# A change to a kernel

A Trainium2 kernel in Tile. Each change is traced through the code before it is run; then its result is given, and at the end why.

## The inputs

From the reference program:

~~~python
D_MODEL = 1024
BATCH = 1
SEQ = 1024
DEPTH = 1
N_META = 16
D_CONV = D_MODEL
CONV_WIDTH = 31
HG_HEADS = 8
HG_DK = 128
HG_DV = D_MODEL // HG_HEADS
D_HK = HG_HEADS * HG_DK
D_HV = HG_HEADS * HG_DV
CHUNK = 64
EPS = 1e-6
SPLIT_SIZES = (D_CONV, D_CONV, D_CONV, D_HK, D_HK, D_HV, D_HV, D_MODEL, D_MODEL)
D_IN = D_CONV * 3 + D_HK * 2 + D_HV * 2 + D_MODEL * 2
_first_inputs = first_inputs
_narrow_inputs = first_inputs
LEFT_CHUNKS = 8
BAND = (LEFT_CHUNKS + 1) * CHUNK
ATT_HEAD_DIM = 64
ATT_HEADS = D_MODEL // 128
ATT_WIDTH = ATT_HEADS * ATT_HEAD_DIM
REL_CLIP = 128
CONV_CH = D_MODEL // 4
CONV_K = 3
SG_WIDTH = D_MODEL // 4
SG_GROUPS = 4
SG_GROUP_DIM = SG_WIDTH // SG_GROUPS
SG_BLOCK = 128
GROUP_DIM = 64
MIX_WIDTH = ATT_WIDTH + CONV_CH + SG_WIDTH
N_GROUPS = MIX_WIDTH // GROUP_DIM
IN_WIDTH = 3 * ATT_WIDTH + 3 * CONV_CH + 2 * SG_WIDTH
D_FF = 4 * D_MODEL
_first_inputs_2 = second_inputs
_narrow_inputs_2 = second_inputs
D_MIX = D_MODEL
OFF_Q = 0
def setup_inputs(seed=0):
    out = dict(first_inputs(seed))
    for name, value in second_inputs(seed + 1).items():
        if name != "x":
            out[name + "_2"] = value
    for name, value in third_inputs(seed + 2).items():
        if name != "x":
            out[name + "_3"] = value
    return out
def setup_inputs(seed=0):
    import zlib
    import numpy as np
    out = dict(_drawn_inputs(seed))
    spreads = {}
    factors = {'rel_bias_2': 2.765}
    for name, (base, spread) in spreads.items():
        noise = np.random.default_rng([zlib.crc32(name.encode()), seed]).standard_normal(out[name].shape)
        drawn = base * np.exp(spread * noise) if base else spread * noise
        out[name] = __import__('jax').numpy.asarray(drawn.astype(out[name].dtype))
    for name, factor in factors.items():
        out[name] = (out[name] * factor).astype(out[name].dtype)
    return out
~~~

## The kernel

This version passes the check below. Parts that the changes do not touch are left out, as marked.

~~~python
from contextlib import ExitStack
import numpy as np
import concourse.bass as bass
from concourse import mybir
F32 = mybir.dt.float32
F32R = mybir.dt.float32r
I32 = mybir.dt.int32
AF = mybir.ActivationFunctionType
ALU = mybir.AluOpType
AX = mybir.AxisListType
PSUM = bass.MemoryType.PSUM
DRAM = bass.MemoryType.DRAM
T = 1024
NM = 16
TM = T + NM
KT = 8
OPS = ("P1", "P2", "P5", "P6", "P7", "P4", "P3")
HALF = 512
XA = NM + HALF
SLOT = 4 * (14 + TM)
WN = 8 * 264
WSPLIT = 4
ALPHA = 2.0 ** 0.25
T2 = ((0, HALF), (HALF, HALF))
NEG = -1e30
VEC_SIZES = (
# ... lines 27 to 31 left out
VECS = {}
NV = 0
# ... lines 34 to 36 left out
class Body:
    def __init__(self, ctx, tc, ins, out):
# ... lines 39 to 41 left out
        self.const = e(tc.tile_pool(name="const", bufs=1))
        self.wp = e(tc.tile_pool(name="wp", bufs=2))
        self.hs = e(tc.tile_pool(name="hs", bufs=8))
        self.dr = e(tc.tile_pool(name="dr", bufs=1, space=DRAM))
        self.psd = e(tc.tile_pool(name="psd", bufs=4, space=PSUM))
        self.pss = e(tc.tile_pool(name="pss", bufs=4, space=PSUM))
        self.wk = e(tc.tile_pool(name="wk", bufs=2))
        nc = self.nc
        c = self.const
        self.vecs = c.tile([128, NV], F32, name="vecs")
        nc.sync.dma_start(out=self.vecs, in_=self.i["vecs"])
        self.ones = c.tile([128, 128], F32, name="ones")
        nc.vector.memset(self.ones, 1.0)
        self.eps6 = c.tile([128, 1], F32, name="eps6")
        nc.vector.memset(self.eps6, 1e-6)
        self.eps5 = c.tile([128, 1], F32, name="eps5")
        nc.vector.memset(self.eps5, 1e-5)
        self.one1 = c.tile([128, 1], F32, name="one1")
        nc.vector.memset(self.one1, 1.0)
    def phase(self, name, bufs=2):
        self.end_phase()
        self.ph = ExitStack()
        self.pw = self.ph.enter_context(self.tc.tile_pool(name="pw" + name, bufs=bufs))
        return self.pw
    def end_phase(self):
        if getattr(self, "ph", None) is not None:
            self.ph.close()
        self.ph = None
    def hp(self):
        return self.tc.high_priority(3000)
    def vec(self, name, j=None, n=1):
        o, k = VECS[name]
        if j is None:
            return self.vecs[:, o:o + k]
        return self.vecs[:, o + j:o + j + n]
    def slot(self, shape, dt=F32, name="slot"):
        return self.hs.tile(shape, dt, tag="slot", name=name)
    def halves(self, name, dt=F32):
        return [self.slot([128, KT, HALF], dt, name=f"{name}{j}") for j in range(2)]
    def weights(self, aps):
        self.wq = list(aps)
        self.wready = []
        self.wnext()
    def wnext(self):
        if not self.wq:
            return
        ap = self.wq.pop(0)
        nc = self.nc
        n = ap.shape[-1]
        with self.tc.high_priority(400):
            raw = self.wp.tile([128, WN], F32, tag="wraw", name="wraw", bufs=1)[:, :n]
            nc.sync.dma_start(out=raw, in_=ap)
            hi = self.wp.tile([128, WN], F32R, tag="whi", name="whi")[:, :n]
            lo = self.wp.tile([128, WN], F32R, tag="wlo", name="wlo")[:, :n]
            for o in range(0, n, n // WSPLIT):
                c = slice(o, o + n // WSPLIT)
                self.split(raw[:, c], hi[:, c], lo[:, c])
        self.wready.append((hi, lo))
    def wget(self, ahead=True):
        if not self.wready:
            self.wnext()
        r = self.wready.pop(0)
        if ahead:
            self.wnext()
        return r
    def split(self, src, hi, lo):
        self.nc.scalar.copy(out=hi, in_=src)
        self.nc.vector.tensor_tensor(out=lo, in0=src, in1=hi.bitcast(F32), op=ALU.subtract)
    def mm3(self, ps, w, x, first, last):
        mm = self.nc.tensor.matmul
        mm(ps, w[0], x[0], start=first, stop=False)
        mm(ps, w[0], x[1], start=False, stop=False)
        mm(ps, w[1], x[0], start=False, stop=last)
    def psum_d(self):
        return self.psd.tile([128, 512], F32, tag="d", name="psd")
    def psum_s(self):
        return self.pss.tile([128, 512], F32, tag="s", name="pss")
    def dense(self, w, f, x, t0=0, n=HALF, kt=KT, ks=None):
        ps = self.psum_d()[:, :n]
        v = [a.rearrange("p (f k c) -> p f k c", k=kt, c=128) for a in w]
        ks = list(ks or range(kt))
        for k in ks:
            y = x(k) if callable(x) else [a[:, k] for a in x]
            self.mm3(ps, [a[:, f, k] for a in v], [a[:, t0:t0 + n] for a in y], k == ks[0], k == ks[-1])
        return ps
    def dense_tok(self, w, x, t0, n=128):
        nf = w[0].shape[-1] // 8
        ps = self.psum_d()[:n, :nf]
        if nf == 256:
            v = [a.rearrange("p (f k c) -> p k f c", k=KT, c=128) for a in w]
        else:
            v = [a.rearrange("p (k c) -> p k c", k=KT) for a in w]
        for k in range(KT):
            self.mm3(ps, [a[:, k, t0:t0 + n] for a in x], [a[:, k] for a in v], k == 0, k == KT - 1)
        return ps
    def colsum(self, src, lhsT=None):
        ps = self.psum_s()[:, :src.shape[-1]]
        self.nc.tensor.matmul(ps, self.ones if lhsT is None else lhsT, src, start=True, stop=True)
        return ps
    def rstd(self, dst, src, scale, eps):
        self.nc.scalar.activation(out=dst, in_=src, func=AF.Sqrt, scale=scale, bias=eps[:dst.shape[0]])
        self.nc.vector.reciprocal(out=dst, in_=dst)
        return dst
    def t(self, tag="t", n=512, dt=F32):
        return self.wk.tile([128, XA], dt, tag=tag, name=tag, bufs=1 if tag == "acc" else 2)[:, :n]
    def p(self, tag, n=TM, **kw):
        return self.pw.tile([128, n], F32, tag=tag, name=tag, **kw)
    def squares(self, c, scale=None):
        V, S = self.nc.vector, self.nc.scalar
        acc = None
        for k in range(KT):
            sq = self.t("acc" if k == 0 else "t")
            kw = {} if scale is None else {"scale": scale[:, k:k + 1]}
            S.activation(out=sq, in_=c(k) if callable(c) else c[:, k], func=AF.Square, **kw)
            if k:
                V.tensor_tensor(out=acc, in0=acc, in1=sq, op=ALU.add)
            else:
                acc = sq
        return acc
    def columns(self, acc):
        n = acc.shape[-1] // 128
        ps = self.psum_s()[:, 0:n]
        for i in range(n):
            self.nc.tensor.matmul(ps[:, i:i + 1], acc[:, 128 * i:128 * i + 128], self.ones[:, 0:1], start=True, stop=True)
        return ps
    def row(self, col):
        n = col.shape[-1]
        ps = self.psum_s()[:, :128 * n]
        for i in range(n):
            self.nc.tensor.matmul(ps[:, 128 * i:128 * i + 128], col[:, i:i + 1].to_broadcast([128, 128]), self.ident,
                                  start=True, stop=True)
        return ps
    def head_wide(self, col):
        wide = self.t("r")
        self.nc.scalar.copy(out=wide.rearrange("p (m c) -> p m c", c=64), in_=col.unsqueeze(2).to_broadcast([128, 8, 64]))
        return wide
    def head_rows(self, wide):
        ps = self.psum_s()
        for m in range(4):
            c = slice(128 * m, 128 * m + 128)
            self.nc.tensor.matmul(ps[:, c], wide[:, c], self.ident, start=True, stop=True)
        return ps
    def col(self):
        return self.wk.tile([128, 4], F32, tag="col", name="col", bufs=8)
    def split_scaled(self, src, scale, hi, lo):
        self.nc.scalar.activation(out=hi, in_=src, func=AF.Copy, scale=scale)
        self.nc.vector.scalar_tensor_tensor(out=lo, in0=src, scalar=scale, in1=hi.bitcast(F32), op0=ALU.mult, op1=ALU.subtract)
    def layernorm_T(self, c, eps, tag="t"):
        V, S = self.nc.vector, self.nc.scalar
        acc = self.t("acc")
        V.tensor_tensor(out=acc, in0=c(0), in1=c(1), op=ALU.add)
        for k in range(2, KT):
            V.tensor_tensor(out=acc, in0=acc, in1=c(k), op=ALU.add)
        mu = self.col()
        S.activation(out=mu, in_=self.columns(acc), func=AF.Copy, scale=1.0 / 1024)
        mu = self.row(mu)
        acc = self.t("acc")
        for k in range(KT):
            V.tensor_tensor(out=c(k), in0=c(k), in1=mu, op=ALU.subtract)
            sq = acc if k == 0 else self.t(tag)
            S.activation(out=sq, in_=c(k), func=AF.Square)
            if k:
                V.tensor_tensor(out=acc, in0=acc, in1=sq, op=ALU.add)
        r = self.row(self.rstd(self.col(), self.columns(acc), 1.0 / 1024, eps))
        for k in range(KT):
            V.tensor_tensor(out=c(k), in0=c(k), in1=r, op=ALU.mult)
    def split_halves(self, src, name, shape=None):
        Y = []
        for hf in range(2):
            y = [self.slot([128, KT, HALF], F32R, name=f"{name}{hf}{j}") for j in range(2)]
            for k in range(KT):
                self.split(src(hf, k), y[0][:, k], y[1][:, k])
            Y.append(y)
        return Y
    def order(self):
        i = self.i
        W = i["w_in"]
# ... lines 219 to 228 left out
        W = i["w_in_2"]
# ... lines 230 to 236 left out
    def run(self):
        nc = self.nc
        self.weights(self.order())
        self.ident = self.const.tile([128, 128], F32, name="ident")
        nc.sync.dma_start(out=self.ident, in_=self.i["ident"])
        H = self.block1()
        self.block3(*self.block2(H))
        self.end_phase()
    def out_proj(self, Y, w_name, ks, res, alpha, post, start=None, each=None):
        V = self.nc.vector
        H, kept = [], {}
        for hf in range(2):
# ... lines 249 to 251 left out
            for p in (2, 3, 1, 0) if hf else range(4):
                w = kept[p] if p in kept else self.wget(hf == 1 or p < 3)
                if hf == 0 and p > 1:
                    kept[p] = w
                for j in range(2):
                    kt = 2 * p + j
                    xr = self.t("xr")
                    with self.hp():
                        self.nc.gpsimd.dma_start(out=xr, in_=res(hf, kt))
                    ps = self.dense(w, j, Y[hf], ks=ks)
                    with self.hp():
                        if alpha is None:
                            V.tensor_tensor(out=h[:, kt], in0=ps, in1=xr, op=ALU.add)
                        else:
                            V.scalar_tensor_tensor(out=h[:, kt], in0=xr, scalar=alpha, in1=ps, op0=ALU.mult, op1=ALU.add)
                    if each is not None:
                        each(hf, kt, h[:, kt])
                if hf == 1 and p == 2:
                    self.wnext()
            if post is not None:
                post(hf, h)
            H.append(h)
        return H
    def mlp_up(self, B, H, up, late=None):
        nc = self.nc
        V, S, PE = nc.vector, nc.scalar, nc.tensor
        self.phase("m", 4)
        hd = self.dr.tile([128, 4, 7, 4, HALF], F32, name="hd")
        def activate(dst, src=None):
            S.activation(out=dst, in_=dst if src is None else src, func=AF.Relu)
            S.activation(out=dst, in_=dst, func=AF.Square)
            return dst
        def store(p, name, src):
            nc.gpsimd.dma_start(out=hd[:, p // 4, OPS.index(name), p % 4], in_=src)
        def sums(p, b11, b12, b21, b22):
            t2, t3, t4 = (self.p("v", HALF) for _ in range(3))
            V.tensor_tensor(out=t3, in0=b22, in1=b12, op=ALU.subtract)
            V.tensor_tensor(out=b12, in0=b12, in1=b11, op=ALU.subtract)
            V.tensor_tensor(out=t2, in0=b22, in1=b12, op=ALU.subtract)
            V.tensor_tensor(out=t4, in0=b21, in1=t2, op=ALU.subtract)
            for name, x in (("P7", t3), ("P5", b12), ("P6", t2), ("P4", t4)):
                store(p, name, x)
        ws = [self.wget(), self.wget(False)]
        hid = {}
        for hf in range(2):
            if hf:
                (b11, b21), (b12, b22) = ([h[:, 4 * kh:4 * kh + 4] for kh in range(2)] for h in H)
                TT = [self.slot([128, 2, 4, HALF], F32R, name=f"T{j}") for j in range(1, 3)]
# ... lines 300 to 315 left out
            for p in range(2):
                for j in range(2):
                    ps = self.dense(ws[p], j, lambda k: [B[hf][k // 4][:, x, k % 4] for x in range(2)])
                    with self.hp():
                        h = hid[j, hf, p] = activate(self.t((("t", "r"), ("xr", "acc"))[hf][j]), ps)
                        if (j, hf) != (0, 1):
                            store(p, {(0, 0): "P1", (1, 0): "P2", (1, 1): "P3"}[j, hf], h)
                if hf:
                    sums(p, *(hid[j, x, p] for j in range(2) for x in range(2)))
        T1, T2, T3, T4 = TT
        (B11, B21), (B12, B22) = B
        moving = {"P1": B11, "P2": B21, "P3": B22, "P4": T4, "P5": T1, "P6": T2, "P7": T3}
        NS = 14
        seq = [(n, name) for n in range(NS) for name in OPS]
        st = [{} for _ in range(NS)]
        ring = []
        def load(n):
            if n < NS:
                raw = self.wp.tile([128, WN], F32, tag="wraw", name="wraw", bufs=1)[:, :2048]
                nc.sync.dma_start(out=raw, in_=self.i[up][2 + n])
                st[n]["A"] = {(f + 1, k + 1): raw[:, 1024 * f + 512 * k:1024 * f + 512 * k + 512] for f in range(2) for k in range(2)}
        def prepare(i):
            n, name = seq[i]
            z = st[n]
            if i % 2 == 0:
                tag = ("whi", "wlo")[i // 2 % 2]
                ring.append(self.wp.tile([128, WN], F32R, tag=tag, name=tag)[:, :2048].rearrange("p (o x c) -> p o x c", o=2, x=2))
            op = z[name] = ring[-1][:, i % 2]
            A = z["A"]
            def combine(key, x, y, o, dst=None):
                z[key] = self.p("s", HALF) if dst is None else dst
                V.tensor_tensor(out=z[key], in0=x, in1=y, op=o)
            if name == "P5":
                combine("S", A[2, 1], A[2, 2], ALU.add)
            elif name == "P6":
                combine("S", z["S"], A[1, 1], ALU.subtract, z["S"])
            elif name == "P7":
                combine("S3", A[1, 1], A[2, 1], ALU.subtract)
            elif name == "P3":
                combine("S4", A[1, 2], z["S"], ALU.subtract)
            src = {"P1": A[1, 1], "P2": A[1, 2], "P3": z.get("S4"), "P4": A[2, 2], "P5": z.get("S"), "P6": z.get("S"),
                   "P7": z.get("S3")}[name]
            self.split(src, op[:, 0], op[:, 1])
            if name == "P3":
                load(n + 1)
        def product(i):
            n, name = seq[i]
            z = st[n]
            ps = z["ps"] = self.psum_s() if i % 2 else self.psum_d()
            w, x = z[name], moving[name]
            for k in range(4):
                c = slice(128 * k, 128 * k + 128)
                self.mm3(ps, [w[:, y, c] for y in range(2)], [x[:, y, k] for y in range(2)], k == 0, k == 3)
            def add(dst, src, ps=ps):
                V.tensor_tensor(out=dst, in0=ps, in1=src, op=ALU.add)
                return dst
            with self.hp():
                if name == "P1":
                    z["P1s"] = self.t("r")
                    S.copy(out=z["P1s"], in_=ps)
                elif name == "P2":
                    z["B11"] = activate(add(self.t("t"), z["P1s"]))
                    store(n + 2, "P1", z["B11"])
                elif name == "P5":
                    z["P5s"] = ps
                elif name == "P6":
                    z["U2"] = add(self.t("xr"), z["P1s"])
                elif name == "P7":
                    z["U3"] = add(self.t("acc"), z["U2"])
                    add(z["U2"], z["U2"], z["P5s"])
                    z["B22"] = activate(add(self.t("r"), z["U3"], z["P5s"]))
                    store(n + 2, "P3", z["B22"])
                elif name == "P4":
                    z["B21"] = activate(add(z["U3"], z["U3"]))
                    store(n + 2, "P2", z["B21"])
                elif name == "P3":
                    z["B12"] = activate(add(z["U2"], z["U2"]))
            if name == "P3":
                sums(n + 2, z["B11"], z["B12"], z["B21"], z["B22"])
        AHEAD = 6
        load(0)
        for i in range(-AHEAD, len(seq)):
            if i + AHEAD < len(seq):
                with self.tc.high_priority(200):
                    prepare(i + AHEAD)
            if i >= 0:
                product(i)
        return hd
    def mlp_down(self, hd, res, alpha, down, done, tokens=False, step=None):
        nc = self.nc
        V, S = nc.vector, nc.scalar
        sums = [self.slot([128, 2, 4, HALF], name=f"sum{j}") for j in range(2)]
        u2, c11, c22, u3 = (x[:, j] for x in sums for j in range(2))
        saved = [self.slot([128, 2, 4 * HALF], name=f"S{j}") for j in range(2)]
        seq = [(name, c) for name in OPS for c in range(4)]
        blocks = {"P1": (0,), "P2": (1,), "P5": (2, 3), "P6": (0,), "P7": (0, 2), "P4": (3,), "P3": (1,)}
        A, ops, banks = {}, {}, {}
        def fetch(i):
            name, c = seq[i]
            A[i] = self.slot([128, 2, 4 * HALF], name="A")
            for j, x in enumerate(blocks[name]):
                nc.sync.dma_start(out=A[i][:, j], in_=down[c, x])
        def prepare(i):
            name, c = seq[i]
            raw = [self.p("v" if i % 2 else "s", HALF) for _ in range(4)]
            for k in range(4):
                nc.gpsimd.dma_start(out=raw[k], in_=hd[:, c, OPS.index(name), k])
            x = self.slot([128, 2, 4, HALF], F32R, name="Bx")
            w = [self.wp.tile([128, WN], F32R, tag=tag, name=tag)[:, :4 * HALF] for tag in ("whi", "wlo")]
            t = A.pop(i)
            s = saved[c // 2][:, c % 2]
            dst, a, b, o = {"P5": (s, t[:, 0], t[:, 1], ALU.add), "P6": (s, s, t[:, 0], ALU.subtract),
                            "P7": (t[:, 0], t[:, 0], t[:, 1], ALU.subtract), "P3": (t[:, 0], t[:, 0], s, ALU.subtract),
                            }.get(name, (t[:, 0], None, None, None))
            for k in range(4):
                u = slice(HALF * k, HALF * k + HALF)
                if a is not None:
                    V.tensor_tensor(out=dst[:, u], in0=a[:, u], in1=b[:, u], op=o)
                self.split(dst[:, u], w[0][:, u], w[1][:, u])
                self.split(raw[k], x[:, 0, k], x[:, 1, k])
            ops[i] = w, x
        def add(dst, x, y):
            V.tensor_tensor(out=dst, in0=x, in1=y, op=ALU.add)
        def residual(dst, src, hf, fh, m):
            i, j = (hf, fh) if tokens else (fh, hf)
            xr = self.t("xr")
            nc.gpsimd.dma_start(out=xr, in_=res[:, 4 * i + m, HALF * j:HALF * j + HALF])
            V.scalar_tensor_tensor(out=dst, in0=xr, scalar=alpha, in1=src, op0=ALU.mult, op1=ALU.add)
        def evacuate(name, m, ps):
            if name == "P1":
                S.copy(out=u2[:, m], in_=ps)
                residual(c11[:, m], ps, 0, 0, m)
            elif name == "P2":
                add(c11[:, m], ps, c11[:, m])
                done(0, 0, m, c11[:, m])
            elif name == "P5":
                S.copy(out=c22[:, m], in_=ps)
            elif name == "P6":
                add(u2[:, m], ps, u2[:, m])
            elif name == "P7":
                add(u3[:, m], ps, u2[:, m])
                add(u2[:, m], u2[:, m], c22[:, m])
                add(c22[:, m], c22[:, m], u3[:, m])
                residual(u3[:, m], u3[:, m], 0, 1, m)
                residual(c22[:, m], c22[:, m], 1, 1, m)
                residual(u2[:, m], u2[:, m], 1, 0, m)
                done(1, 1, m, c22[:, m])
            elif name == "P4":
                add(u3[:, m], ps, u3[:, m])
                done(0, 1, m, u3[:, m])
            elif name == "P3":
                add(u2[:, m], ps, u2[:, m])
                done(1, 0, m, u2[:, m])
        def product(i):
            name, c = seq[i]
            w, x = ops.pop(i)
            if c == 0:
                banks[name] = [(self.psum_s if OPS.index(name) % 2 else self.psum_d)() for _ in range(4)]
            if step is not None:
                step(name, c)
            for m in range(4):
                ps = banks[name][m]
                for k in range(4):
                    if tokens:
                        a = [x[:, y, k, 128 * m:128 * m + 128] for y in range(2)]
                        b = [y[:, HALF * k:HALF * k + HALF] for y in w]
                    else:
                        a = [y[:, HALF * k + 128 * m:HALF * k + 128 * m + 128] for y in w]
                        b = [x[:, y, k] for y in range(2)]
                    self.mm3(ps, a, b, c == 0 and k == 0, c == 3 and k == 3)
                if c == 3:
                    with self.hp():
                        evacuate(name, m, ps)
        fetch(0)
        fetch(1)
        for i in range(-1, len(seq)):
            if i + 1 < len(seq):
                with self.tc.high_priority(100):
                    prepare(i + 1)
                    if i + 3 < len(seq):
                        fetch(i + 3)
            if i >= 0:
                product(i)
        self.wnext()
        return [[c11, u3], [u2, c22]]
    def block1(self):
        nc, tc = self.nc, self.tc
        V, S = nc.vector, nc.scalar
        wk = self.phase("1", 4)
        HV = ((0, XA), (XA, HALF))
        X = []
        for hf, (t0, n) in enumerate(HV):
            xf = self.slot([128, KT, n], name="xf")
            for k in range(0, KT, 2):
                nc.sync.dma_start(out=xf[:, k:k + 2], in_=self.i["xT"][:, k:k + 2, t0:t0 + n])
            r = self.t("r", n)
            halves = [slice(u0, u0 + n // 2) for u0 in range(0, n, n // 2)]
            ps = [self.psum_s()[:, :n // 2] for u in halves]
            for k in range(KT):
                sq = self.p("A")[:, :n]
                S.activation(out=sq, in_=xf[:, k], func=AF.Square)
                for u, q in zip(halves, ps):
                    nc.tensor.matmul(q, self.ones, sq[:, u], start=k == 0, stop=k == KT - 1)
            for u, q in zip(halves, ps):
                self.rstd(r[:, u], q, 1.0 / 1024, self.eps6)
            x = [self.slot([128, KT, n], F32R, name=f"X{hf}{j}") for j in range(2)]
            for k in range(KT):
                V.scalar_tensor_tensor(out=xf[:, k], in0=xf[:, k], scalar=self.vec("norm_g", k), in1=r,
                                       op0=ALU.mult, op1=ALU.mult)
                self.split(xf[:, k], x[0][:, k], x[1][:, k])
            X.append(x)
        ALL = ((0, 0, 0, 264), (264, 0, 264, 264), (XA, 1, 0, HALF))
        NOM = ((0, 0, NM, HALF), (HALF, 1, 0, HALF))
        lb = self.const.tile([128, 4, 8], F32, name="lb")
        V.tensor_tensor(out=lb[:, 0], in0=self.vec("lb0"), in1=self.vec("lb1"), op=ALU.max)
        for j in range(2):
            V.tensor_tensor(out=lb[:, 1 + j], in0=self.vec(f"lb{j}"), in1=lb[:, 0], op=ALU.subtract)
            S.activation(out=lb[:, 1 + j], in_=lb[:, 1 + j], func=AF.Exp)
        V.tensor_tensor(out=lb[:, 2], in0=lb[:, 1], in1=lb[:, 2], op=ALU.add)
        V.reciprocal(out=lb[:, 2], in_=lb[:, 2])
        V.tensor_tensor(out=lb[:, 0], in0=lb[:, 1], in1=lb[:, 2], op=ALU.mult)
        V.tensor_scalar(out=lb[:, 3], in0=lb[:, 0], scalar1=-1.0, scalar2=1.0, op0=ALU.mult, op1=ALU.add)
        od = self.dr.tile([128, KT, T], F32, name="od")
        gates = [self.dr.tile([128, KT, T], F32, name=nm) for nm in ("mconv", "mrec")]
        CA = [self.slot([128, 4, 14 + TM], name=f"CA{j}") for j in range(2)]
        for j in range(2):
            nc.gpsimd.memset(CA[j][:, :, 0:14], 0.0)
        C = lambda hf, k: CA[k // 4][:, k % 4, HALF * hf:HALF * hf + HALF]
        sa = self.slot([128, 2304 + 1152 + 448 + 128], name="hgA")
# ... lines 545 to 554 left out
        for hp in range(4):
# ... lines 556 to 560 left out
            for j in range(2):
# ... lines 562 to 566 left out
                V.tensor_scalar(out=k, in0=f, scalar1=-1.0, scalar2=1.0, op0=ALU.mult, op1=ALU.add)
                ks.append(k)
            wq = self.wget()
            for j in range(2):
# ... lines 571 to 573 left out
            for m in range(9):
                hf, t0, n = (0, 0, NM) if m == 8 else (0, NM + 128 * m, 128) if m < 4 else (1, 128 * (m - 4), 128)
                S.copy(out=v[:n, m], in_=self.dense_tok(wi, X[hf], t0, n))
            for j in range(2):
                self.hgrn_head(2 * hp + j, fs[j], ks[j], qs[j], v[:, :, 128 * j:128 * j + 128], attn, masks, kT, st, ob, od)
            wb, wa = self.wget(), self.wget()
            for j in range(2):
# ... lines 581 to 590 left out
                with tc.high_priority(-100000):
                    for t0, n in T2:
                        c = self.t("acc")
                        S.activation(out=c, in_=a[:, t0:t0 + n], func=AF.Identity, scale=self.vec("conv_w", 31 * kt),
                                     bias=self.vec("conv_b", kt))
# ... lines 596 to 608 left out
        O = self.halves("O")
# ... lines 610 to 621 left out
        for hf in range(2):
            self.layernorm_T(lambda k: C(hf, k), self.eps6, "xr")
            for k in range(KT):
                S.activation(out=C(hf, k), in_=C(hf, k), func=AF.Silu, scale=self.vec("ln_g", k), bias=self.vec("ln_b", k))
        zd = self.dr.tile([128, KT, T], F32, name="zd")
# ... lines 627 to 635 left out
        def convolved():
            for hf in range(2):
                for k in range(KT):
                    g = self.t("r")
                    nc.gpsimd.dma_start(out=g, in_=zd[:, k, HALF * hf:HALF * hf + HALF])
                    c = C(hf, k)
                    V.tensor_tensor(out=c, in0=c, in1=g, op=ALU.mult)
        M = None
        for src, gate in ((lambda hf, k: O[hf][:, k], gates[1]), (C, gates[0])):
            Y = self.split_halves(src, "Y")
            first = M is None
            if first:
                M = self.halves("M")
                convolved()
            for p in range(4):
                w = self.wget()
                for j in range(2):
                    kt = 2 * p + j
                    for hf, (t0, n) in enumerate(T2):
                        g = self.t("xr")
                        with self.hp():
                            nc.gpsimd.dma_start(out=g, in_=gate[:, kt, t0:t0 + n])
# ... lines 658 to 663 left out
        Y = self.split_halves(lambda hf, k: M[hf][:, k], "Ym")
        self.end_phase()
        gg = self.const.tile([128, 8], F32, name="gg")
        V.tensor_tensor(out=gg, in0=self.vec("final_g"), in1=self.vec("mix_g"), op=ALU.mult)
        self.x2 = self.dr.tile([128, KT, T], F32, name="x2")
        self.N = []
        H = self.out_proj(Y, "w_out", range(KT), lambda hf, kt: self.i["xT"][:, kt, NM + HALF * hf:NM + HALF * hf + HALF], None, None,
                          lambda hf: self.N.append([self.slot([128, KT, HALF], F32R, name=f"N{hf}{j}") for j in range(2)]),
                          lambda hf, kt, h: self.split_scaled(h, gg[:, kt:kt + 1], self.N[hf][0][:, kt], self.N[hf][1][:, kt]))
        self.rc, self.rb = [], []
        for hf, h in enumerate(H):
# ... lines 675 to 679 left out
            V.tensor_tensor(out=r2, in0=r1, in1=r2, op=ALU.mult)
            self.rc.append(r2)
            rb = self.t("xr")
            S.copy(out=rb, in_=self.row(r2))
            self.rb.append(rb)
            rb = self.row(r1)
            for k in range(KT):
                V.scalar_tensor_tensor(out=h[:, k], in0=h[:, k], scalar=self.vec("final_g", k), in1=rb, op0=ALU.mult, op1=ALU.mult)
                nc.gpsimd.dma_start(out=self.x2[:, k, HALF * hf:HALF * hf + HALF], in_=h[:, k])
    def hgrn_head(self, h, f, k, q, v, attn, masks, kT, st, ob, od):
        nc = self.nc
        V, S, PE = nc.vector, nc.scalar, nc.tensor
        unit = lambda m: slice(NM + 128 * m, NM + 128 * m + 128)
        G, g0 = f, NM
        for lv in range(7):
            L = 1 << lv
# ... lines 696 to 709 left out
            V.tensor_tensor(out=kv, in0=kv, in1=gk[:, :, 1:2].to_broadcast([128, n2, L]), op=ALU.mult)
            G2 = self.t("xr", n2)
            V.tensor_tensor(out=G2, in0=gk[:, :, 0], in1=gk[:, :, 1], op=ALU.mult)
            G, g0 = G2, (NM // (2 * L) if o0 == 0 else 0)
        ps = self.psum_s()
        PE.transpose(ps[:NM, :128], k[:, 0:NM], self.ident)
        S.copy(out=kT[:NM, 8], in_=ps[:NM, :128])
        for b in range(2):
            ps = self.psum_s()
            for i in range(4):
                PE.transpose(ps[:, 128 * i:128 * i + 128], k[:, unit(4 * b + i)], self.ident)
            S.copy(out=kT[:, 4 * b:4 * b + 4], in_=ps)
        ps = self.psum_s()
        PE.matmul(ps[:, :128], kT[:NM, 8], v[:NM, 8], start=True, stop=True)
        S.copy(out=st[0], in_=ps[:, :128])
        for b in range(2):
            ps = self.psum_s()
# ... lines 727 to 733 left out
        for b in range(2):
# ... lines 735 to 742 left out
            o = ob[:, 512 * b:512 * b + 512]
            S.copy(out=o, in_=ps)
            sq = self.t("r")
            S.activation(out=sq, in_=ps, func=AF.Square)
# ... lines 747 to 749 left out
    def block2(self, _):
        nc, tc = self.nc, self.tc
        V, S, PE = nc.vector, nc.scalar, nc.tensor
        N = self.N
        wk = self.phase("2", 2)
        rb, rc = self.rb, self.rc
        sgw = self.t("acc").rearrange("p (g t) -> p g t", g=4)
        nc.sync.dma_start(out=sgw, in_=self.i["sg_w"])
        tril = wk.tile([128, 128], F32, name="tril", bufs=1)
        nc.sync.dma_start(out=tril, in_=self.i["tri"])
        V.tensor_tensor(out=sgw, in0=sgw, in1=tril.unsqueeze(1).to_broadcast([128, 4, 128]), op=ALU.mult)
        vt = self.slot([128, 8, 512], name="vt")
        ws = [self.wget(), self.wget()]
        for hf in range(2):
            for p in range(2):
                for m in range(4 * hf, 4 * hf + 4):
                    ps = self.dense_tok(ws[p], N[hf], 128 * (m % 4))
                    with self.hp():
                        S.copy(out=vt[:, m, 256 * p:256 * p + 256], in_=ps)
        for m in range(8):
            S.activation(out=vt[:, m], in_=vt[:, m], func=AF.Copy, scale=rc[m // 4][:, m % 4:m % 4 + 1])
        blk = wk.tile([128, 2], F32, name="blk", bufs=1)
# ... lines 772 to 776 left out
        def project(i):
            w = self.wget()
            for hf in range(2):
                for j in range(2):
                    ps = self.dense(w, j, N[hf])
                    hi, lo = (qk[i % 2][:, j, x, HALF * hf:HALF * hf + HALF] for x in range(2))
                    a = self.t("t")
                    V.scalar_tensor_tensor(out=a, in0=ps, scalar=0.125 if j == 0 else 1.0, in1=rb[hf], op0=ALU.mult, op1=ALU.mult)
                    self.split(a, hi, lo)
                    yield
# ... lines 787 to 806 left out
        def values(i, e, m, s):
# ... lines 808 to 811 left out
            for o in range(0, nk, 4):
                l = min(4, nk - o)
                ps = self.psum_s()
                for j in range(l):
                    PE.transpose(ps[:, 128 * j:128 * j + 128], s[:, 128 * (o + j):128 * (o + j) + 128], self.ident)
                (S.copy if m % 2 or o else V.tensor_copy)(out=pT[:, 128 * o:128 * (o + l)], in_=ps[:, :128 * l])
            if nk < 5:
                ps = self.psum_s()
            ps = ps[rows, 128:256]
            for j in range(nk):
                PE.matmul(ps, vt[:, m + 1 - nk + j, 64 * h:64 * h + 64], pT[:, 128 * j:128 * j + 128],
                          start=j == 0, stop=j == nk - 1)
            (V.tensor_copy if m % 2 else S.copy)(out=ya[rows, i, 128 * m:128 * m + 128], in_=ps)
        def normalise(i, ss):
            ps = self.psum_s()[:, 0:16]
# ... lines 827 to 844 left out
        for i in range(4):
# ... lines 846 to 849 left out
            for e in range(2):
                bias = self.p("bias", 640)
                nc.sync.dma_start(out=bias, in_=self.i["bias"][2 * i + e])
                for m in range(8):
# ... lines 854 to 858 left out
                    last = u
                    if e == 0 and m == 2 and i:
                        behind = normalise(i - 1, ss0)
                    if m % 3 == 2:
# ... lines 863 to 882 left out
        bs = wk.tile([128, 8, 6], F32, name="bs", bufs=1)
        mv = wk.tile([128, 8, 2], F32, name="mv", bufs=1)
# ... lines 885 to 898 left out
        gr = wk.tile([128, 8, 4], F32, name="gr", bufs=1)
# ... lines 900 to 934 left out
        Z = []
        for hf in range(2):
            z = [self.slot([128, KT, HALF], F32R, name=f"Z{hf}{j}") for j in range(2)]
            Z.append(z)
            for k in range(4):
                self.split(ya[:, k, HALF * hf:HALF * hf + HALF], z[0][:, k], z[1][:, k])
# ... lines 941 to 967 left out
        res = self.dr.tile([128, KT, T], F32, name="res")
        B = []
        def post(hf, h):
            r = self.row(self.rstd(self.col(), self.columns(self.squares(h)), 1.0 / 1024, self.eps6))
            B.append([self.slot([128, 2, 4, HALF], F32R, name=f"B{hf}{j}") for j in range(2)])
            for k in range(KT):
                V.scalar_tensor_tensor(out=h[:, k], in0=h[:, k], scalar=self.vec("mlp_g", k), in1=r, op0=ALU.mult, op1=ALU.mult)
                b = B[hf][k // 4]
                self.split(h[:, k], b[:, 0, k % 4], b[:, 1, k % 4])
        Hn = self.out_proj(Z, "w_out_2", (0, 1, 2, 3, 6, 7, 4, 5), lambda hf, kt: self.x2[:, kt, HALF * hf:HALF * hf + HALF], None, post,
                          each=lambda hf, kt, h: nc.gpsimd.dma_start(out=res[:, kt, HALF * hf:HALF * hf + HALF], in_=h))
        self.x3 = self.dr.tile([128, KT, T], F32, name="x3")
        g = self.vec("fin2_g")
        squares, tiles = {}, []
        def operand(hf, kt, h):
            if len(self.N) == hf:
                self.N.append([self.slot([128, KT, HALF], F32R, name=f"N{hf}{j}") for j in range(2)])
            self.split_scaled(h, g[:, kt:kt + 1], self.N[hf][0][:, kt], self.N[hf][1][:, kt])
        def done(hf, fh, m, h):
            first = hf not in squares
            if first:
                squares[hf] = self.t("r" if hf else "acc")
            sq = squares[hf] if first else self.t("t")
            S.activation(out=sq, in_=h, func=AF.Square)
            if not first:
                V.tensor_tensor(out=squares[hf], in0=squares[hf], in1=sq, op=ALU.add)
            if (hf, fh) == (1, 0):
                operand(hf, m, h)
            else:
                tiles.append((hf, 4 * fh + m, h))
        def step(name, c):
            if name == "P3" and c > 1:
                for x in tiles:
                    if x[0] == c - 2:
                        operand(*x)
        H = self.mlp_down(self.mlp_up(B, Hn, "w_up_2"), res, 1.0, self.i["w_down_2"], done, step=step)
        self.rc, self.rb = [], []
        def scale(hf):
            r = self.rstd(self.col(), self.columns(squares[hf]), 1.0 / 1024, self.eps6)
            rb = self.t("r")
            S.copy(out=rb, in_=self.row(r))
            self.rc.append(r)
            self.rb.append(rb)
        def store(hf):
            for k in range(KT):
                h = H[hf][k // 4][:, k % 4]
                V.scalar_tensor_tensor(out=h, in0=h, scalar=g[:, k:k + 1], in1=self.rb[hf], op0=ALU.mult, op1=ALU.mult)
            for k in range(0, KT, 4):
                nc.gpsimd.dma_start(out=self.x3[:, k:k + 4, HALF * hf:HALF * hf + HALF], in_=H[hf][k // 4])
        return scale, store
    def block3(self, scale, store):
        nc, tc = self.nc, self.tc
        V, S, PE = nc.vector, nc.scalar, nc.tensor
        X, rb, rc = self.N, self.rb, self.rc
        wk = self.phase("3", 2)
        one = lambda name, shape: wk.tile(shape, F32, name=name, bufs=1)
# ... lines 1024 to 1029 left out
        for hf in range(2):
            for m in range(4 * hf, 4 * hf + 4):
                ps = self.dense_tok(ws[0], X[hf], 128 * (m % 4))
                with self.hp():
                    S.copy(out=v1[:, m, 0:2, 0:128], in_=ps[:, 0:256].rearrange("p (h c) -> p h c", h=2))
                    V.tensor_copy(out=gt[:, m], in_=ps[:, 256:264])
            scale(hf)
            for m in range(4 * hf, 4 * hf + 4):
                ps = self.dense_tok(ws[1], X[hf], 128 * (m % 4))
                with self.hp():
                    S.copy(out=v1[:, m, 2:4, 0:128], in_=ps.rearrange("p (h c) -> p h c", h=2))
        for m in range(8):
            r = rc[m // 4][:, m % 4:m % 4 + 1]
            V.scalar_tensor_tensor(out=gt[:, m], in0=gt[:, m], scalar=r, in1=bg, op0=ALU.mult, op1=ALU.add)
            S.activation(out=v1[:, m, :, 0:128], in_=v1[:, m, :, 0:128], func=AF.Copy, scale=r)
        for hf in range(2):
# ... lines 1046 to 1052 left out
        V.tensor_scalar(out=c3(lf), in0=gt[:, :, 4:8], scalar1=-1.0, scalar2=None, op0=ALU.mult)
        V.tensor_tensor(out=c3(l2), in0=gt[:, :, 4:8], in1=c3(lf), op=ALU.min)
        S.activation(out=l2, in_=l2, func=AF.Exp)
        S.activation(out=l2, in_=l2, func=AF.Ln, bias=self.one1)
        V.tensor_scalar_min(out=c3(lf), in0=gt[:, :, 4:8], scalar1=0.0)
        V.tensor_tensor(out=lf, in0=lf, in1=l2, op=ALU.subtract)
        ps = self.psum_s()
        PE.matmul(ps[:, :32], tri, lf, start=True, stop=True)
        a, b = one("a", [128, 32]), one("b", [128, 32])
        S.copy(out=a, in_=ps[:, :32])
        V.tensor_tensor(out=c3(b), in0=gt[:, :, 0:4], in1=c3(a), op=ALU.subtract)
        rows = one("rows", [32, 2, 128])
        ps = self.psum_s()
        PE.transpose(ps[:32, 0:128], b, self.ident)
        PE.transpose(ps[:32, 128:256], a, self.ident)
        S.copy(out=rows, in_=ps[:32, 0:256].rearrange("p (j t) -> p j t", j=2))
        cm = one("cm", [32, 128])
        V.tensor_tensor_scan(out=cm, data0=rows[:, 0], data1=rows[:, 0], initial=-3.0e38, op0=ALU.max, op1=ALU.max)
        ps = self.psum_s()
        PE.transpose(ps[:1, 0:32], rows[:, 1, 127:128], self.ident[:32, :32])
        PE.transpose(ps[:1, 32:64], cm[:, 127:128], self.ident[:32, :32])
        r1 = one("r1", [1, 6, 32])
        S.copy(out=r1[:, 0:2], in_=ps[:1, 0:64].rearrange("p (j t) -> p j t", j=2))
        V.tensor_tensor(out=r1[:, 1], in0=r1[:, 0], in1=r1[:, 1], op=ALU.add)
        for h in range(4):
# ... lines 1078 to 1080 left out
        V.tensor_copy(out=r1[:, 3, 4:32], in_=r1[:, 2, 0:28])
        V.tensor_tensor(out=r1[:, 4], in0=r1[:, 0], in1=r1[:, 3], op=ALU.add)
        V.tensor_tensor(out=r1[:, 4], in0=r1[:, 4], in1=r1[:, 2], op=ALU.subtract)
        S.activation(out=r1[:, 4], in_=r1[:, 4], func=AF.Exp)
        V.tensor_tensor(out=r1[:, 5], in0=r1[:, 0], in1=r1[:, 2], op=ALU.subtract)
        ps = self.psum_s()
        PE.matmul(ps[:, :96], self.ones[0:1, :], r1[:, 3:6].rearrange("p j t -> p (j t)"), start=True, stop=True)
        bc = one("bc", [128, 3, 32])
        S.copy(out=bc, in_=ps[:, :96].rearrange("p (j t) -> p j t", j=3))
        ps = self.psum_s()
        PE.transpose(ps[:, 0:32], cm, self.ident[:32, :32])
        mx, si, em, we = (one(n, [128, 32]) for n in ("mx", "si", "em", "we"))
        V.tensor_tensor(out=mx, in0=ps[:, 0:32], in1=bc[:, 0], op=ALU.max)
        V.tensor_tensor(out=si, in0=bc[:, 0], in1=mx, op=ALU.subtract)
        S.activation(out=si, in_=si, func=AF.Exp)
        V.tensor_tensor(out=em, in0=a, in1=mx, op=ALU.add)
        S.activation(out=em, in_=em, func=AF.Exp, scale=-1.0)
        V.tensor_tensor(out=we, in0=b, in1=bc[:, 2], op=ALU.add)
        S.activation(out=we, in_=we, func=AF.Exp)
        ps = self.psum_s()
        PE.transpose(ps[:32, 0:128], mx, self.ident)
        R = one("R", [32, 128])
        S.activation(out=R, in_=ps[:32, 0:128], func=AF.Copy, scale=-1.0)
        og = self.slot([128, 4, T], name="og")
        hh = self.slot([128, 8, 4, 128], name="hh")
        for h in range(4):
# ... lines 1107 to 1146 left out
            for g in ((0, 1, 2), (3, 4, 5), (6, 7)):
# ... lines 1148 to 1150 left out
                for i, c in enumerate(g):
# ... lines 1152 to 1157 left out
                    if c < 7:
# ... lines 1159 to 1163 left out
                        else:
                            S.copy(out=cs[:, 1], in_=pc)
                i0 = 1 if g[0] == 0 else 0
                if i0:
                    S.copy(out=nd[:, 0], in_=pn[:, 0])
                V.tensor_tensor(out=nd[:, g[i0]:g[-1] + 1], in0=pn[:, i0:], in1=it[:, i0:n], op=ALU.add)
            den = nd[:, :, 128]
# ... lines 1171 to 1202 left out
                    src = dst
                d = s1[:, 1 + (g + 1) % 2, 16:]
                V.scalar_tensor_tensor(out=d, in0=src[:, 16:], scalar=1.0 / win, in1=s1[:, 0, 16:], op0=ALU.mult, op1=ALU.subtract)
                V.tensor_tensor(out=src[:, 16:32], in0=src[:, 16:32], in1=inv[:, g], op=ALU.mult)
                V.tensor_tensor(out=d[:, 0:16], in0=src[:, 16:32], in1=s1[:, 0, 16:32], op=ALU.subtract)
                for hf in range(2):
                    ps = self.psum_s()
                    PE.matmul(ps, wpl[:, g], d[:, HALF * hf:HALF * hf + HALF], start=True, stop=True)
                    S.activation(out=yp[:, g, HALF * hf:HALF * hf + HALF], in_=ps, func=AF.Copy, scale=self.vec("pool_s", g))
        for p in range(2):
            w = self.wget()
            for j in range(2):
                h = 2 * p + j
                for hf in range(2):
                    o = og[:, h, HALF * hf:HALF * hf + HALF]
                    V.tensor_tensor(out=o, in0=self.dense(w, j, X[hf]), in1=rb[hf], op=ALU.mult)
                    S.activation(out=o, in_=o, func=AF.Sigmoid)
                    ps = self.psum_s()
                    for i in range(4):
                        PE.transpose(ps[:, 128 * i:128 * i + 128], hh[:, 4 * hf + i, h], self.ident)
                    V.scalar_tensor_tensor(out=o, in0=ps, scalar=self.vec("hn_g", h), in1=o, op0=ALU.mult, op1=ALU.mult)
        Z = []
        for hf in range(2):
            z = [self.slot([128, KT, HALF], F32R, name=f"Zm{hf}{j}") for j in range(2)]
            for k in (4, 5, 6, 7, 0, 1, 2, 3):
                self.split((og if k < 4 else yp)[:, k % 4, HALF * hf:HALF * hf + HALF], z[0][:, k], z[1][:, k])
            Z.append(z)
        self.end_phase()
        B = []
        res = self.dr.tile([128, 8, 1024], F32, name="res")
        def post(hf, h):
            self.layernorm_T(lambda k: h[:, k], self.eps5)
            B.append([self.slot([128, 2, 4, HALF], F32R, name=f"B{hf}{j}") for j in range(2)])
            for k in range(KT):
                S.activation(out=h[:, k], in_=h[:, k], func=AF.Identity, scale=self.vec("ln1_g", k), bias=self.vec("ln1_b", k))
                b = B[hf][k // 4]
                self.split(h[:, k], b[:, 0, k % 4], b[:, 1, k % 4])
        H = self.out_proj(Z, "w_out_3", (4, 5, 6, 7, 0, 1, 2, 3), lambda hf, kt: self.x3[:, kt, HALF * hf:HALF * hf + HALF], ALPHA, post)
        def turn(hf):
            for m in range(4):
                for fh in range(2):
                    ps = self.psum_s()
                    for k in range(4):
                        PE.transpose(ps[:, 128 * k:128 * k + 128], H[hf][:, 4 * fh + k, 128 * m:128 * m + 128], self.ident)
                    t = self.t("xr")
                    S.copy(out=t, in_=ps)
                    nc.gpsimd.dma_start(out=res[:, 4 * hf + m, HALF * fh:HALF * fh + HALF], in_=t)
        turn(0)
        hd = self.mlp_up(B, H, "w_ff1_3", lambda: turn(1))
        gb = self.wp.tile([128, WN], F32, tag="wraw", name="ln2", bufs=1)[:, :2048].rearrange("p (j c) -> p j c", j=2)
        nc.sync.dma_start(out=gb, in_=self.i["ln2"])
        bs, mv = self.p("bs", 8 * 12, bufs=1).rearrange("p (c h s) -> p c h s", c=8, h=2), self.p("mv", 8 * 3, bufs=1).rearrange("p (c s) -> p c s", c=8)
        tiles = {}
        def done(hf, fh, m, y):
            c = 4 * hf + m
            V.bn_stats(out=bs[:, c, fh], in_=y)
            if c not in tiles:
                tiles[c] = fh, y
                return
            mu, r, s = (mv[:, c, j:j + 1] for j in range(3))
            V.bn_aggr(out=mv[:, c, 0:2], in_=bs[:, c])
            self.rstd(r, r, 1.0, self.eps5)
            V.tensor_scalar(out=s, in0=mu, scalar1=r, scalar2=-1.0, op0=ALU.mult, op1=ALU.mult)
            for fh, y in (tiles[c], (fh, y)):
                u = slice(HALF * fh, HALF * fh + HALF)
                S.activation(out=y, in_=y, func=AF.Identity, scale=r, bias=s)
                V.tensor_tensor(out=y, in0=y, in1=gb[:, 0, u], op=ALU.mult)
                nc.gpsimd.tensor_tensor(out=y, in0=y, in1=gb[:, 1, u], op=ALU.add)
                nc.sync.dma_start(out=self.out[:, c, u], in_=y)
        self.mlp_down(hd, res, ALPHA, self.i["w_ff2_3"], done, True)
def pairs(w, nf=2):
    k, n = w.shape
    kt = 16 // nf
    return np.ascontiguousarray(
        w.reshape(k // (128 * kt), kt, 128, n // (128 * nf), nf, 128).transpose(0, 3, 2, 4, 1, 5).reshape(-1, 128, 2048))
def cols(v):
    return v.reshape(-1, 128).T
def layout(d):
    a = {}
    xm = np.concatenate([d["meta_tokens"], d["x"][0]], axis=0)
    a["xT"] = np.ascontiguousarray(xm.T.reshape(8, 128, TM).transpose(1, 0, 2))
    a["w_in"] = pairs(d["w_in"][0]).reshape(9, 4, 128, 2048)
    for n in ("w_conv_out", "w_rec_out", "w_out", "w_out_2", "w_up_2", "w_out_3", "w_ff1_3"):
        a[n] = pairs(d[n][0])
    for n in ("w_down_2", "w_ff2_3"):
        a[n] = np.ascontiguousarray(d[n][0].reshape(4, 4, 2, 128, 2, 512).transpose(0, 4, 2, 3, 1, 5).reshape(4, 4, 128, 2048))
    w = d["w_in_2"][0]
    il = lambda q, k: np.concatenate([q.reshape(1024, 4, 1, 128), k.reshape(1024, 4, 1, 128)], axis=2).reshape(1024, 1024)
    a["w_in_2"] = pairs(np.concatenate([il(w[:, 0:512], w[:, 512:1024]), w[:, 1024:]], axis=1))
    w = d["w_in_3"][0]
# ... lines 1293 to 1326 left out
    for lv in range(7):
        L = 1 << lv
        ms.append((s // (2 * L) == c // L) & (s % (2 * L) < L))
    a["masks"] = np.ascontiguousarray(np.stack(ms, axis=1)).astype(np.int32)
    win = np.array([2, 4, 8, 16])[:, None]
# ... lines 1332 to 1334 left out
def kernel(**inputs):
# ... lines 1336 to 1340 left out
    aps = {n[3:-5]: nc.dram_tensor(n, v.shape, mybir.dt.from_np(v.dtype), kind="ExternalInput").ap() for n, v in arrays.items()}
    out = nc.dram_tensor("out_0_dram", (128, 8, 1024), F32, kind="ExternalOutput").ap()
# ... lines 1343 to 1349 left out
~~~

## The check

Each version is built for the chip and then run in the instruction-level simulator with its race detector on. The run must end, and the outputs must be finite and agree with the reference within bounds. A version can fail by a data race, a semaphore race, a deadlock, NaN or inf, wrong values, a read of memory that it has not written, or a refusal by the build. The simulator fills memory that was never written with NaN and refuses most reads of bytes that still belong to an earlier tile. Tile gives a tile its slot at its first write; tiles of one tag take their slots in the order in which the code first writes them, while other ready work may be reordered; a deadlock over slots is found when the kernel is built.

## Change 1, to the kernel above

~~~diff
--- before.py
+++ after.py
@@ -404,9 +404,7 @@
     def mlp_down(self, hd, res, alpha, down, done, tokens=False, step=None):
         nc = self.nc
         V, S = nc.vector, nc.scalar
-        sums = [self.slot([128, 2, 4, HALF], name=f"sum{j}") for j in range(2)]
-        u2, c11, c22, u3 = (x[:, j] for x in sums for j in range(2))
-        saved = [self.slot([128, 2, 4 * HALF], name=f"S{j}") for j in range(2)]
+        H, saved = [], []
         seq = [(name, c) for name in OPS for c in range(4)]
         blocks = {"P1": (0,), "P2": (1,), "P5": (2, 3), "P6": (0,), "P7": (0, 2), "P4": (3,), "P3": (1,)}
         A, ops, banks = {}, {}, {}
@@ -423,7 +421,9 @@
             x = self.slot([128, 2, 4, HALF], F32R, name="Bx")
             w = [self.wp.tile([128, WN], F32R, tag=tag, name=tag)[:, :4 * HALF] for tag in ("whi", "wlo")]
             t = A.pop(i)
-            s = saved[c // 2][:, c % 2]
+            if name == "P5" and c % 2 == 0:
+                saved.append(self.slot([128, 2, 4 * HALF], name="S"))
+            s = saved[c // 2][:, c % 2] if saved else None
             dst, a, b, o = {"P5": (s, t[:, 0], t[:, 1], ALU.add), "P6": (s, s, t[:, 0], ALU.subtract),
                             "P7": (t[:, 0], t[:, 0], t[:, 1], ALU.subtract), "P3": (t[:, 0], t[:, 0], s, ALU.subtract),
                             }.get(name, (t[:, 0], None, None, None))
@@ -442,6 +442,7 @@
             nc.gpsimd.dma_start(out=xr, in_=res[:, 4 * i + m, HALF * j:HALF * j + HALF])
             V.scalar_tensor_tensor(out=dst, in0=xr, scalar=alpha, in1=src, op0=ALU.mult, op1=ALU.add)
         def evacuate(name, m, ps):
+            u2, c11, c22, u3 = H
             if name == "P1":
                 S.copy(out=u2[:, m], in_=ps)
                 residual(c11[:, m], ps, 0, 0, m)
@@ -454,12 +455,6 @@
                 add(u2[:, m], ps, u2[:, m])
             elif name == "P7":
                 add(u3[:, m], ps, u2[:, m])
-                add(u2[:, m], u2[:, m], c22[:, m])
-                add(c22[:, m], c22[:, m], u3[:, m])
-                residual(u3[:, m], u3[:, m], 0, 1, m)
-                residual(c22[:, m], c22[:, m], 1, 1, m)
-                residual(u2[:, m], u2[:, m], 1, 0, m)
-                done(1, 1, m, c22[:, m])
             elif name == "P4":
                 add(u3[:, m], ps, u3[:, m])
                 done(0, 1, m, u3[:, m])
@@ -471,6 +466,10 @@
             w, x = ops.pop(i)
             if c == 0:
                 banks[name] = [(self.psum_s if OPS.index(name) % 2 else self.psum_d)() for _ in range(4)]
+            if (name, c) == ("P1", 2):
+                for j in range(2):
+                    t = self.slot([128, 2, 4, HALF], name=f"sum{j}")
+                    H.extend((t[:, 0], t[:, 1]))
             if step is not None:
                 step(name, c)
             for m in range(4):
@@ -486,6 +485,14 @@
                 if c == 3:
                     with self.hp():
                         evacuate(name, m, ps)
+                if (name, c) == ("P7", 3):
+                    u2, _, c22, u3 = (h[:, m] for h in H)
+                    add(u2, u2, c22)
+                    add(c22, c22, u3)
+                    residual(u3, u3, 0, 1, m)
+                    residual(c22, c22, 1, 1, m)
+                    residual(u2, u2, 1, 0, m)
+                    done(1, 1, m, c22)
         fetch(0)
         fetch(1)
         for i in range(-1, len(seq)):
@@ -497,6 +504,7 @@
             if i >= 0:
                 product(i)
         self.wnext()
+        u2, c11, c22, u3 = H
         return [[c11, u3], [u2, c22]]
     def block1(self):
         nc, tc = self.nc, self.tc
@@ -1244,8 +1252,8 @@
                     ps = self.psum_s()
                     for k in range(4):
                         PE.transpose(ps[:, 128 * k:128 * k + 128], H[hf][:, 4 * fh + k, 128 * m:128 * m + 128], self.ident)
-                    t = self.t("xr")
-                    S.copy(out=t, in_=ps)
+                    t = self.t("acc" if m % 3 == 2 else "xr")
+                    (V.tensor_copy if hf and fh else S.copy)(out=t, in_=ps)
                     nc.gpsimd.dma_start(out=res[:, 4 * hf + m, HALF * fh:HALF * fh + HALF], in_=t)
         turn(0)
         hd = self.mlp_up(B, H, "w_ff1_3", lambda: turn(1))
~~~

### Trace

1. The diff in its order.
 a. `mlp_down` head: the up-front `sums` and `saved` tiles (tag "slot", pool hs, 8 bufs) become the empty lists `H, saved`.
 b. `prepare`: a tile "S" is appended at P5 for c = 0 and c = 2; `s` is None while `saved` is empty.
 c. `evacuate`: unpacks `u2, c11, c22, u3 = H`; the P7 branch keeps only the PSUM add.
 d. `product`: at ("P1", 2) two "sum" tiles are made and four views are put in `H`.
 e. `product`: after `evacuate` at ("P7", 3) come two adds, three residuals and `done(1, 1, m, c22)`, outside `self.hp()`.
 f. End of `mlp_down`: unpacks `H` for the return.
 g. `turn`: m = 2 takes tag "acc" (1 buf) in place of "xr" (2 bufs); for hf = 1, fh = 1 the PSUM copy runs on Vector.

2. Hunks a and d, indices. `H.extend((t[:, 0], t[:, 1]))` for j = 0 gives sum0[:,0], sum0[:,1]; for j = 1 it gives sum1[:,0], sum1[:,1]. Unpacked as `u2, c11, c22, u3`, that is the same mapping as the removed `(x[:, j] for x in sums for j in range(2))`. Each view is [128, 4, 512]. Is `H` filled before the first unpack? `seq[2]` is ("P1", 2), so product(2) fills it. `evacuate` runs only under `if c == 3`, first in product(3). The condition holds once per call, so `H` ends with four entries. The name `H` is local to `mlp_down` and hides nothing used there.

3. Hunk b by hand. In `prepare(0..7)` the names are P1 and P2, `saved` is empty and `s` is None. The dict still builds `(s, t[:, 0], t[:, 1], ...)`, which only places None in a tuple, and `.get` returns the default `(t[:, 0], None, None, None)`. No None is sliced.
 prepare(8) = (P5, 0): append, `saved[0][:, 0]`. prepare(9): `saved[0][:, 1]`. prepare(10): append, `saved[1][:, 0]`. prepare(11): `saved[1][:, 1]`. From prepare(12) on, (P6, 0), both exist. P7 does not use `s` as an operand, and P4 takes the default.
 Who writes `s` before P6 reads it? P5's `V.tensor_tensor(out=dst[:, u], ...)` over k = 0..3 covers all 2048 columns of that half, per c. P6 for the same c reads exactly that half and P3 reads it after P6. No unwritten bytes are read.

4. Slots of tag "slot". Does moving the tile() calls change who gets which slot? A slot is taken at the first write, and the order of first writes must be compared.
 Before: A0, A1, Bx0, A2, Bx1, A3, and so on; sum0 at product(3), m = 0, through `S.copy(out=u2[:, m], in_=ps)`; S0 in prepare(8), S1 in prepare(10); sum1 at product(11) through `S.copy(out=c22[:, m], in_=ps)`.
 After: those same lines are still the first writes, in the same places: prepare(8) is called at loop i = 7, prepare(10) at i = 9, product(11) at i = 11. The order of first writes is the same list. The four long-lived tiles still leave four slots for A and Bx, and no tile lives longer than it did. The only difference is when Python makes the object, so no new cycle over slots arises.
 Sizes: [128, 2, 2048] and [128, 2, 4, 512] are both 4096 words, under SLOT's 4152.

5. Hunks c and e: arithmetic of P7. For each m, `add(u3[:, m], ps, u2[:, m])` comes first, inside `evacuate`. Then, in the same trip of `for m`, `add(u2, u2, c22)`, `add(c22, c22, u3)`, residuals of u3, c22, u2 and `done`. The new names are `h[:, m]`, [128, 512], the slices the old lines used. The order of values is identical: c22 takes u3 before the residual alters u3. The guard names P7 and c = 3, so the block runs four times, m = 0..3, as before.

6. Can P4's high-priority evacuation pass the now lower-priority residual of u3? P4 runs `add(u3[:, m], ps, u3[:, m])`, reading u3 that `residual(u3, ...)` writes. The residual precedes it in program order, the dependency is on tracked tile accesses, and priority only picks among ready instructions. The add waits. The same holds for P3's `add(u2[:, m], ps, u2[:, m])` after `residual(u2, u2, 1, 0, m)`, and for `operand(*x)` in `step("P3", 3)`, which reads c22 after its residual. No unordered pair appears. The Trainium skill's page on VectorE warns that same-engine order alone does not protect a read after a write; here the semaphores come from the tracked dependencies, not from queue order.

7. Could the priority drop cause a cycle over the work tags? The moved residuals take "xr" twelve times (2 bufs), each filled by the gpsimd DMA and consumed by one Vector op, then free. Within `mlp_down` the only other user of "xr" is P1's residual, earlier in code. `done(1, 1, ...)` takes "r" once for `squares[1]` and then "t". P4's `done(0, 1, ...)` takes "t" later in code and must follow; each "t" is released by an add into `squares`. `squares[0]` in the single "acc" buffer is held from P2, and nothing in `mlp_down` asks for another "acc". PSUM: the only reader of P7's banks in this part is the u3 add, still in `hp()`, so the "d" banks that P3 needs are freed without the moved work. P4 holds "s" banks until the residuals finish, and those need no PSUM. The chain ends.

8. `tiles` and `squares` in block2: entries are appended in code order, P2 (0, m), P7 (1, 4+m), P4 (0, 4+m), before `step("P3", 2)`. That order is unchanged. In block3, `done(1, 1, m, y)` stores `tiles[4 + m] = fh, y` at P7 and P3's call finds it, as `if c not in tiles` requires.

9. Hunk f: `return [[c11, u3], [u2, c22]]` reads names unpacked just above it. The former outer names are gone, and each nested function that uses them now binds its own.

10. Hunk g, operands. `self.t("acc")` gives [128, 512] F32 from a [128, 528] tile, the shape of "xr". `V.tensor_copy(out=t, in_=ps)` reads one PSUM input and writes SBUF in fp32, which the Trainium skill's PSUM page allows for VectorE. The four transposes fill 512 columns of ps, so the whole source is written. The gpsimd DMA reads `t`, not PSUM.

11. Hunk g, waits on "acc". `m % 3 == 2` holds only for m = 2, so each turn writes two "acc" tiles, one after the other in a single buffer; the second waits for the DMA of the first, which needs nothing later. turn(0): the previous owner is the second `acc` of `layernorm_T`, last read by `self.columns(acc)`, already issued. turn(1): called as `late` inside `mlp_up`. The printed hf = 1 products hold `hid` in "xr" and "acc" until `sums`. If turn(1) came after such a hold and before its `sums`, the single buffer would block.
 The call lies in left-out lines: the printed loop `for p in range(2)` contains no `late()`, nor do the lines after it, and the gap stands between `TT = ...` and that loop. So turn(1) precedes every hf = 1 `hid`, while the hf = 0 ones sit in "t" and "r" (two each). "acc" is then free by the printed lines. Whether the left-out lines hold an "acc" tile of their own across `late()` cannot be read here, and no printed line shows it.

12. turn(1) still reads H[1] before its slot goes to later T tiles. Its "acc" copies depend only on PSUM and on the DMA of the prior "acc" tile, so that release is delayed at most.

13. Weighing. No step led to a failure. Hunks a to f keep the indices, the order of first writes and the order of arithmetic; only priority and engine choice change. The riskiest new access is turn(1)'s write to the single "acc" buffer in `mlp_up`; what closes it is `(("t", "r"), ("xr", "acc"))[hf][j]`, which puts the hf = 0 holds elsewhere, with the hf = 1 holds after the call. Were it to fail, a deadlock from the unseen lines would be the likeliest form. The forecast is that it passes.

Verdict before the run: it passes the check (chance of passing: 88 in 100).

### Result

The version passed the check.

## Why change 1 passed

A near version deadlocked:

~~~text
DeadlockException: Deadlock detected!
Tile t_22270 (needed by I-22271, InstTensorCopy from kernel.py::1256) is waiting for a slot of tag 't' (without tag= or offset=, a tile's tag is its name) of pool 'wk' (bufs=2); all of that tag's slots are held by t_22116, t_22174.
Tile r_22286 (needed by I-22287, InstTensorCopy from kernel.py::1256) is waiting for a slot of tag 'r' (without tag= or offset=, a tile's tag is its name) of pool 'wk' (bufs=2); all of that tag's slots are held by r_22145, r_22203.
[cut]
~~~

From that version to this one:

~~~diff
--- before.py
+++ after.py
@@ -1253,5 +1253,5 @@
                     for k in range(4):
                         PE.transpose(ps[:, 128 * k:128 * k + 128], H[hf][:, 4 * fh + k, 128 * m:128 * m + 128], self.ident)
-                    t = self.t(("xr", "t", "r")[m % 3])
+                    t = self.t("acc" if m % 3 == 2 else "xr")
                     (V.tensor_copy if hf and fh else S.copy)(out=t, in_=ps)
                     nc.gpsimd.dma_start(out=res[:, 4 * hf + m, HALF * fh:HALF * fh + HALF], in_=t)
~~~

The riskiest place is the tag chosen in `turn`. `turn(1)` is handed to `mlp_up` as `late`; the call itself is in left-out lines. The hf = 0 results of `mlp_up` go to `(("t", "r"), ("xr", "acc"))[hf][j]`: p = 0 and 1 put two tiles in "t" and two in "r", which fills both tags (bufs=2). Only `sums(p, *(hid[j, x, p] ...))`, under `if hf:`, consumes them for good.

The near version wrote `self.t(("xr", "t", "r")[m % 3])`. Its message shows this: t_22270 waits while t_22116 and t_22174 hold "t", and r_22286 waits while r_22145 and r_22203 hold "r". The rest is cut, so the closing of the cycle is likely only: the four copies of m = 1 and 2 keep all four "s" banks, m = 3 gets no bank, and its "xr" tile must be written before the hf = 1 `hid` in "xr", without which `sums` never frees anything.

`self.t("acc" if m % 3 == 2 else "xr")` avoids both full tags. Each "xr" or "acc" tile is released by its own DMA to `res`, so turn(1) can drain before the hf = 1 holds begin. The rule on slots and first-write order comes from the check's text; the holders' names come from the message, and that they are the hf = 0 `hid` tiles is read from the code.

On a chip. No chip run of this version is shown, and a pass in the simulator leaves that open.

The trace in hindsight. The forecast was right. Step 11 decided it: hf = 0 holds lie in "t" and "r", two each, and turn(1) uses neither. Step 4 is false in "under SLOT's 4152": `4 * (14 + TM)` with TM = 1040 is 4216; the 4096-word tiles still fit. Step 13's "only priority and engine choice change" leaves out the tag that hunk g changes and that step 11 treats. Step 11's place for the `late` call rested on left-out lines; the near message supports that turn(1) waits while the hf = 0 tiles are held, and the pass settles the doubt about an unseen "acc" holder blocking it in the build. Step 11 did not follow why a wait there would close a cycle through the "s" banks and "xr".

To carry over. When a callback run inside another routine changes its work-tile tags, list which tags that routine holds across the call and what frees them. Pick tags whose tiles are released without the code that follows the call.
